# A change to a kernel

A Trainium2 kernel in Tile. Each change is traced through the code before it is run; then its result is given, and at the end why.

## The inputs

From the reference program:

~~~python
D_MODEL = 2048
BATCH = 1
SEQ = 512
DEPTH = 1
CHUNK = 64
MIX_WIDTH = D_MODEL
POOL_WIDTH = MIX_WIDTH // 2
POOL_WINDOWS = (2, 4, 8, 16)
POOL_GROUP = POOL_WIDTH // len(POOL_WINDOWS)
HGRN_WIDTH = MIX_WIDTH - POOL_WIDTH
HGRN_HEAD_DIM = 128
HGRN_HEADS = HGRN_WIDTH // HGRN_HEAD_DIM
IN_WIDTH = POOL_WIDTH + 4 * HGRN_WIDTH
D_FF = 4 * D_MODEL
EPS = 1e-6
kernel_name = "hybrid_pool_hgrn2_sandwich_block"
_drawn_inputs = setup_inputs
def setup_inputs(seed: int = 0) -> dict:
    key = jax.random.key(seed)
    ks = jax.random.split(key, 16)
    f32 = jnp.float32
    nrm = lambda k, s, sc: jax.random.normal(k, s, f32) * sc
    gain = lambda k, s: 1.0 + 0.05 * jax.random.normal(k, s, f32)
    return {
        "x": jax.random.normal(ks[0], (BATCH, SEQ, D_MODEL), f32),
        "w_in": nrm(ks[1], (DEPTH, D_MODEL, IN_WIDTH), D_MODEL ** -0.5),
        "pool_w": nrm(ks[2], (DEPTH, len(POOL_WINDOWS), POOL_GROUP, POOL_GROUP), POOL_GROUP ** -0.5),
        "pool_b": nrm(ks[3], (DEPTH, len(POOL_WINDOWS), POOL_GROUP), 0.02),
        "pool_scale": gain(ks[4], (DEPTH, POOL_WIDTH)),
        "lb_logits": nrm(ks[5], (DEPTH + 1, HGRN_WIDTH), 0.5),
        "hgrn_norm_w": gain(ks[6], (DEPTH, HGRN_WIDTH)),
        "w_out": nrm(ks[7], (DEPTH, MIX_WIDTH, D_MODEL), MIX_WIDTH ** -0.5),
        "norm_mix_pre": gain(ks[8], (DEPTH, D_MODEL)),
        "norm_mix_post": gain(ks[9], (DEPTH, D_MODEL)),
        "norm_mlp_pre": gain(ks[10], (DEPTH, D_MODEL)),
        "norm_mlp_post": gain(ks[11], (DEPTH, D_MODEL)),
        "w_mlp_in": nrm(ks[12], (DEPTH, D_MODEL, D_FF), D_MODEL ** -0.5),
        "w_mlp_out": nrm(ks[13], (DEPTH, D_FF, D_MODEL), D_FF ** -0.5),
    }
def setup_inputs(seed=0):
    import zlib
    import numpy as np
    out = dict(_drawn_inputs(seed))
    spreads = {}
    factors = {'pool_b': 5.34}
    for name, (base, spread) in spreads.items():
        noise = np.random.default_rng([zlib.crc32(name.encode()), seed]).standard_normal(out[name].shape)
        drawn = base * np.exp(spread * noise) if base else spread * noise
        out[name] = __import__('jax').numpy.asarray(drawn.astype(out[name].dtype))
    for name, factor in factors.items():
        out[name] = (out[name] * factor).astype(out[name].dtype)
    return out
~~~

## The kernel

This version passes the check below. Parts that the changes do not touch are left out, as marked.

~~~python
from contextlib import ExitStack
import concourse.bass as bass
import concourse.tile as tile
from concourse import mybir
from concourse.masks import make_identity
from concourse._compat import with_exitstack
F32 = mybir.dt.float32
F32R = mybir.dt.float32r
U32 = mybir.dt.uint32
AF = mybir.ActivationFunctionType
ALU = mybir.AluOpType
AX = mybir.AxisListType
PSUM = bass.MemoryType.PSUM
P = 128
T = 512
NT = T // P
D = 2048
DFF = 8192
# ... lines 19 to 23 left out
def hybrid_block(
    ctx: ExitStack,
# ... lines 26 to 37 left out
    norm_mlp_post: bass.AP,
    w_mlp_in: bass.AP,
    w_mlp_out: bass.AP,
    out: bass.AP,
):
    nc = tc.nc
    ctx.enter_context(tc.manual_schedule())
    x2d = x[0]
    out2d = out[0]
    w_in2 = w_in[0]
    w_out2 = w_out[0]
    w1 = w_mlp_in[0]
    w2 = w_mlp_out[0]
    const = ctx.enter_context(tc.tile_pool(name="const", bufs=1))
    small = ctx.enter_context(tc.tile_pool(name="small", bufs=2))
    pairs = ctx.enter_context(tc.tile_pool(name="pairs", bufs=6))
# ... lines 54 to 62 stand in the diff
    nc.gpsimd.memset(ones, 1.0)
    ones_r = const.tile([P, P], F32R, name="ones_r")
    nc.vector.tensor_copy(ones_r, ones)
    masks = {}
    for m in LEVELS[:-2]:
        nb = 64 // m
        mk = const.tile([P, nb, m], F32, name=f"mask{m}")
        nc.gpsimd.memset(mk, 1.0)
        nc.gpsimd.affine_select(out=mk, in_=mk, compare_op=ALU.is_ge, fill=0.0,
                                base=0, pattern=[[-2 * m, nb], [0, m]], channel_multiplier=1)
        nc.gpsimd.affine_select(out=mk, in_=mk, compare_op=ALU.is_ge, fill=0.0,
                                base=m - 1, pattern=[[2 * m, nb], [0, m]], channel_multiplier=-1)
        masks[m] = mk
    edge = {}
# ... lines 77 to 81 left out
    NV = 56
# ... lines 83 to 89 left out
    r0 = 0
    voff = {}
    for nm, ap in (("mpre", norm_mlp_pre), ("hnw", hgrn_norm_w),
                   ("pscale", pool_scale), ("lb0", lb_logits[0:1]), ("lb1", lb_logits[1:2])):
        n = ap.shape[1] // P
        nc.gpsimd.dma_start(vrows[r0:r0 + n, :], ap[0].rearrange("(r c) -> r c", c=P))
        voff[nm] = r0
        r0 += n
    nc.gpsimd.dma_start(vrows[r0:r0 + 8, :], pool_b[0].rearrange("g (r c) -> (g r) c", c=P))
    voff["pb"] = r0
    vec = const.tile([P, NV], F32, name="vec")
    def vcol(nm, i):
        return vec[:, voff[nm] + i:voff[nm] + i + 1]
    def vcols(nm, n):
        return vec[:, voff[nm]:voff[nm] + n]
    def rsqrt_tiny(dst, m_ap, n):
        s = small.tile([P, n], F32, name="rs_s")
        nc.scalar.activation(out=s, in_=m_ap, func=AF.Sqrt)
        nc.vector.reciprocal(out=dst, in_=s)
        t = small.tile([P, n], F32, name="rs_t")
        nc.vector.tensor_tensor(out=t, in0=dst, in1=dst, op=ALU.mult)
        nc.vector.tensor_tensor(out=t, in0=t, in1=m_ap, op=ALU.mult)
        nc.vector.tensor_scalar(out=t, in0=t, scalar1=-0.5, scalar2=1.5, op0=ALU.mult, op1=ALU.add)
        nc.vector.tensor_tensor(out=dst, in0=dst, in1=t, op=ALU.mult)
    def mean_eps(dst, ss, n):
        nc.vector.tensor_scalar(out=dst, in0=ss, scalar1=1.0 / n, scalar2=EPS, op0=ALU.mult, op1=ALU.add)
    def row_bcast(dst, col):
        dg = small.tile([P, NT, P], F32, tag="junk", name="rb_dg")
        nc.vector.tensor_tensor(out=dg, in0=ident.unsqueeze(1).to_broadcast([P, NT, P]),
                                in1=col.unsqueeze(2).to_broadcast([P, NT, P]), op=ALU.mult)
        yield 2
        ps = pss.tile([P, T], F32, tag="s", name="rb_ps")
        nc.tensor.matmul(ps, ones, dg.rearrange("p a b -> p (a b)"), start=True, stop=True)
        nc.scalar.copy(out=dst, in_=ps)
    class Clock:
        def __init__(self):
            self.tasks = []
        def add(self, gen, wait=0):
            self.tasks.append([wait, gen])
        def tick(self):
            for tk in list(self.tasks):
                if tk[0] > 0:
                    tk[0] -= 1
                if tk[0] == 0:
                    try:
                        tk[0] = next(tk[1])
                    except StopIteration:
                        self.tasks.remove(tk)
        def drain(self):
            while self.tasks:
                self.tick()
    clock = Clock()
# ... lines 142 to 148 stand in the diff
            return g
        next(g, None)
# ... lines 151 to 156 stand in the diff
        raw = wraw.tile([P, 4, 512], F32, tag="raw", name=f"wr{i}")
        src = ap[r:r + 512, c:c + 512].rearrange("(kt p) c -> p kt c", p=P)
        wtiles[i] = raw
        n = 4 // pieces
        for k in range(0, 4, n):
            nc.sync.dma_start(raw[:, k:k + n, :], src[:, k:k + n, :])
            yield
# ... lines 164 to 175 stand in the diff
            ks = slice(k, k + n)
            nc.scalar.copy(out=hi[:, ks, :], in_=raw[:, ks, :])
            nc.vector.tensor_tensor(out=lo[:, ks, :], in0=raw[:, ks, :], in1=hi[:, ks, :].bitcast(F32),
                                    op=ALU.subtract)
            if k + n < 4:
                yield
    def w_split(pieces=2):
# ... lines 183 to 191 stand in the diff
        i = unit_no[0]
        unit_no[0] += 1
        while wnext["split"] <= i:
            w_split()
            w_dma()
        return wtiles.pop(i)
    def block(bank, act, w, j, w_stationary, first, last, kts=range(4)):
        (ah, al), (wh, wl) = act, w
        js = slice(j * P, (j + 1) * P)
        for kt in kts:
            if w_stationary:
                ops = ((wh[:, kt, js], ah[:, kt, :]), (wh[:, kt, js], al[:, kt, :]),
                       (wl[:, kt, js], ah[:, kt, :]))
            else:
                ops = ((ah[:, kt, js], wh[:, kt, :]), (ah[:, kt, js], wl[:, kt, :]),
                       (al[:, kt, js], wh[:, kt, :]))
            for oi, (l, r) in enumerate(ops):
# ... lines 209 to 216 stand in the diff
            act = acts[ui]
            if banks is None:
                banks = new_banks(name)
            if feeder and ui == 0:
                sp = w_split_gen(4)
                feeder(0, 0)
                next(sp, None)
                w = take_unit()
                for kt in range(4):
                    if kt < 3:
                        feeder(0, kt + 1)
                        next(sp, None)
                    if kt == 2:
                        next(sp, None)
                        w_dma()
                        sp = w_split_gen(2)
                        next(sp, None)
                    for j in range(4):
                        block(banks[j], act, w, j, w_stationary, True, n == 1, kts=(kt,))
                    clock.tick()
                    if kt == 2:
                        next(sp, None)
                        w_dma()
                    if kt:
                        feeder(1, kt - 1)
                feeder(1, 3)
                continue
            w = take_unit()
            sp = w_split_gen(2)
            for j in range(4):
                block(banks[j], act, w, j, w_stationary, ui == 0, ui == n - 1)
                if ui == n - 1:
                    evac(j, banks[j])
                if feeder and ui < n - 1:
                    feeder(ui + 1, j)
                if j < 2:
                    next(sp, None)
                    if j == 1:
                        w_dma()
                clock.tick()
        if merge:
            ws = []
            for _ in range(merge):
                if wnext["split"] <= unit_no[0]:
                    w_split(4)
                    w_dma()
                ws.append(take_unit())
            if banks is None:
                banks = new_banks(name)
            for j in range(4):
                for k in range(merge):
                    ui = n - merge + k
                    block(banks[j], acts[ui], ws[k], j, w_stationary, ui == 0, ui == n - 1)
# ... lines 270 to 275 stand in the diff
        for u in range(4):
            wlist.append((w_in2, u * 512, c * 512))
    mix_rows = (1024, 0, 1536, 512)
    for n in range(4):
# ... lines 280 to 296 stand in the diff
    rbc = const.tile([P, T], F32, name="rbc")
    hg = tc.tile_pool(name="hg", bufs=1)
    hgp = hg.__enter__()
    xts = []
    for u in range(4):
        xt = hgp.tile([P, NT, 512], F32, tag=("Q", "K", "V", "ST")[u], name=f"xt{u}")
        src = x2d[:, u * 512:(u + 1) * 512].rearrange("(t p) c -> p t c", p=P)
        xts.append(xt)
        if u == 0:
            first_w = w_dma(4)
            for k in range(4):
                nc.sync.dma_start(xt[:, :, k * P:(k + 1) * P], src[:, :, k * P:(k + 1) * P])
                next(first_w, None)
        else:
            nc.sync.dma_start(xt, src)
        if u == 1:
            w_dma()
    def keep_warm(n):
        ps = pss.tile([P, P], F32, tag="s", name="warm_ps")
        for _ in range(n):
            nc.tensor.matmul(ps, ident, ones, start=True, stop=True)
    keep_warm(6)
    npre = const.tile([P, 16], F32, name="npre")
    pps = pss.tile([P, 512], F32, tag="s", name="pps")
    nc.tensor.transpose(out=pps[:, :16], in_=prow, identity=ident[:16, :16])
    nc.vector.tensor_copy(npre, pps[:, :16])
    def vec_task():
        vps = pss.tile([P, 512], F32, tag="s", name="vps")
        nc.tensor.transpose(out=vps[:, :NV], in_=vrows, identity=ident[:NV, :NV])
        nc.vector.tensor_copy(vec, vps[:, :NV])
        yield 1
    def feed(pair, kt, srcs, gain):
        ph, pl = pair
        ps = pss.tile([P, 512], F32, tag="s", name="fps")
        for t in range(NT):
            nc.tensor.transpose(out=ps[:, t * P:(t + 1) * P], in_=srcs[t], identity=ident)
        nc.scalar.activation(out=ph[:, kt, :], in_=ps, func=AF.Copy, scale=gain)
        nc.vector.scalar_tensor_tensor(out=pl[:, kt, :], in0=ps, scalar=gain, in1=ph[:, kt, :].bitcast(F32),
                                       op0=ALU.mult, op1=ALU.subtract)
    def feed_x(u, kt):
        feed(xT[u], kt, [xts[u][:, t, kt * P:(kt + 1) * P] for t in range(NT)], npre[:, u * 4 + kt:u * 4 + kt + 1])
    def norm1_task():
        for u in range(4):
            for t in range(NT):
                junk = small.tile([P, 512], F32, tag="junk", name="junk")
                nc.scalar.activation(out=junk, in_=xts[u][:, t, :], func=AF.Square,
                                     accum_out=ss_x[:, t, u:u + 1])
# ... lines 344 to 368 left out
    def pool_chunk(c, tags):
        st = {}
        UW = PAD + T
        def evac(j, bank):
            if j == 0:
                st["U"] = hgp.tile([P, 4, UW], F32, tag=tags[0], name=f"pu{c}")
                nc.gpsimd.memset(st["U"][:, :, 0:PAD], 0.0)
                st["pw"] = hgp.tile([P, 2, 2, 256], F32, tag="ST", name=f"pw{c}")
                nc.sync.dma_start(st["pw"], pool_w[0, 2 * c:2 * c + 2].rearrange("g (ct p) o -> p g ct o", p=P))
            nc.vector.tensor_tensor(out=st["U"][:, j, PAD:], in0=bank, in1=rbc, op=ALU.mult)
        def task():
            U = st["U"]
            A = hgp.tile([P, 4, UW], F32, tag=tags[1], name=f"pa{c}")
            B = hgp.tile([P, 4, UW], F32, tag=tags[2], name=f"pb{c}")
            def add(dst, src, sh, lo, sl):
                nc.vector.tensor_tensor(out=dst[:, sl, lo:], in0=src[:, sl, lo:], in1=src[:, sl, lo - sh:UW - sh],
                                        op=ALU.add)
# ... lines 386 to 396 left out
            def split(g, sl, s):
# ... lines 398 to 440 left out
    class Hgrn:
# ... lines 442 to 479 left out
                pr = small.tile([P, 512], F32, tag="junk", name="pr")
# ... lines 481 to 533 left out
        def merge(self, m, hp, ps):
            nb = 64 // m
            dst = self.ST[:, 2 * hp:2 * hp + 2].rearrange("p h w (b two i) -> p (h w) b two i", two=2, i=m)
            src = ps.rearrange("p (x b i) -> p x b i", b=nb, i=m)
# ... lines 538 to 541 left out
            else:
                mk = masks[m].bitcast(U32).unsqueeze(1).to_broadcast([P, 8, nb, m])
                nc.vector.copy_predicated(dst[:, :, :, 1, :], mk, src)
        def states(self):
            self.S = []
            kts = {}
            for h in range(5):
                if h < 4:
                    tp = pss.tile([P, NT, P], F32, tag="s", name="ktps")
# ... lines 551 to 554 left out
                if h:
# ... lines 556 to 560 left out
                    S = hgp.tile([P, 3, P], F32, tag=f"S{g}", name=f"S{self.c}_{g}")
# ... lines 562 to 568 left out
        def outputs(self):
            c = self.c
            ssh = small.tile([P, 4, NT], F32, name="ssh")
            for h in range(4):
                hs = slice(h * P, (h + 1) * P)
# ... lines 574 to 580 left out
                sq = small.tile([P, 512], F32, tag="junk", name="junk")
# ... lines 582 to 589 left out
            ph, pl = new_pair(f"mh{c}")
# ... lines 591 to 596 left out
            for h in range(4):
                ps = pss.tile([P, 512], F32, tag="s", name="ops")
                for w in range(NT):
                    nc.tensor.transpose(out=ps[:, w * P:(w + 1) * P], in_=self.G[:, w, h * P:(h + 1) * P],
                                        identity=ident)
                g = vcol("hnw", 4 * c + h)
                nc.scalar.activation(out=ph[:, h, :], in_=ps, func=AF.Copy, scale=g)
                nc.vector.scalar_tensor_tensor(out=pl[:, h, :], in0=ps, scalar=g, in1=ph[:, h, :].bitcast(F32),
                                               op0=ALU.mult, op1=ALU.subtract)
                yield 1
# ... lines 607 to 615 left out
    def chain(*gens):
        for g in gens:
            yield from g()
    clock.add(norm1_task(), 3)
    clock.add(vec_task(), 9)
    clock.add(lower_bound_task(), 14)
    for ci, c in enumerate(proj_order):
        gemm_group(f"pj{c}", xT, c not in (V0, V1, G0, G1), evacs[c],
                   feeder=feed_x if ci == 0 else None)
        if c == U0:
            clock.add(pt0(), 1)
        elif c == U1:
            clock.add(pt1(), 1)
        elif c in (F0, F1):
            clock.add(hgr[c == F1].gates(), 1)
        elif c in (G0, G1):
            clock.add(hgr[c == G1].outputs(), 1)
    class MixActs:
        order = (("h", 0), ("p", 0), ("h", 1), ("p", 1))
        def __len__(self):
            return 4
        def __getitem__(self, i):
            return mixp[self.order[i]]
    ss_m = const.tile([P, NT, 4], F32, name="ss_m")
# ... lines 640 to 649 stand in the diff
    def row_rstd(t):
        ss = small.tile([P, 1], F32, name="sst")
        m = small.tile([P, 1], F32, name="msq")
        y = small.tile([P, 1], F32, name="rt_y")
        r = small.tile([P, 1], F32, name="rt")
        nc.vector.tensor_reduce(out=ss, in_=ss_m[:, t, :], axis=AX.X, op=ALU.add)
        nc.scalar.activation(out=y, in_=ss, func=AF.Sqrt, scale=1.0 / D, bias=eps_t)
        mean_eps(m, ss, D)
        nc.vector.reciprocal(out=y, in_=y)
# ... lines 659 to 704 stand in the diff
                late_pools()
            yv = late["Y"][t][:, n * 512:(n + 1) * 512]
            junk = small.tile([P, 512], F32, tag="junk", name="junk")
            nc.scalar.activation(out=junk, in_=bank, func=AF.Square, accum_out=ss_m[:, t, n:n + 1])
            nc.vector.tensor_tensor(out=yv, in0=bank, in1=late["wpost"][:, n * 512:(n + 1) * 512], op=ALU.mult)
# ... lines 710 to 789 stand in the diff
    import numpy as np
    import concourse.bacc as bacc
    from concourse.bass_utils import run_bass_kernel_spmd
    nc = bacc.Bacc("TRN2", target_bir_lowering=False, num_devices=1)
    arrays, args = {}, []
    for name in _INS:
        a = np.ascontiguousarray(inputs[name])
        arrays[f"in_{name}"] = a
        args.append(nc.dram_tensor(f"in_{name}", a.shape, mybir.dt.from_np(a.dtype), kind="ExternalInput").ap())
    args.append(nc.dram_tensor("out_0", (1, T, D), F32, kind="ExternalOutput").ap())
    with tile.TileContext(nc) as tc:
        hybrid_block(tc, *args)
    r = run_bass_kernel_spmd(nc, [arrays], core_ids=[0])
    return r.results[0]["out_0"]
~~~

## The check

Each version is built for the chip and then run in the instruction-level simulator with its race detector on. The run must end, and the outputs must be finite and agree with the reference within bounds. A version can fail by a data race, a semaphore race, a deadlock, NaN or inf, wrong values, a read of memory that it has not written, or a refusal by the build. The simulator fills memory that was never written with NaN and refuses most reads of bytes that still belong to an earlier tile. Tile gives a tile its slot at its first write; tiles of one tag take their slots in the order in which the code first writes them, while other ready work may be reordered; a deadlock over slots is found when the kernel is built.

## Change 1, to the kernel above

~~~diff
--- before.py
+++ after.py
@@ -54,9 +54,11 @@
     wraw = ctx.enter_context(tc.tile_pool(name="wraw", bufs=2))
     wspl = ctx.enter_context(tc.tile_pool(name="wspl", bufs=2))
     dram = ctx.enter_context(tc.tile_pool(name="dram", bufs=1, space=bass.MemoryType.DRAM))
-    psg = ctx.enter_context(tc.tile_pool(name="psg", bufs=4, space=PSUM))
-    pss = ctx.enter_context(tc.tile_pool(name="pss", bufs=4, space=PSUM))
+    psg = ctx.enter_context(tc.tile_pool(name="psg", bufs=2, space=PSUM))
+    pss_pool = tc.tile_pool(name="pss", bufs=4, space=PSUM)
+    pss = pss_pool.__enter__()
     x2_dram = dram.tile([T, D], F32, name="x2_dram")
+    h1_dram = dram.tile([DFF // 512, 2, P, 4, 256], F32, name="h1_dram")
     ident = const.tile([P, P], F32, name="ident")
     make_identity(nc, ident)
     ones = const.tile([P, P], F32, name="ones")
@@ -142,7 +144,7 @@
     wlist = []
     wtiles = {}
     wnext = {"dma": 0, "split": 0}
-    w_home = {}
+    behind = {"dma": [], "split": []}
     def w_dma(pieces=1):
         g = w_dma_gen(pieces)
         if pieces > 1:
@@ -151,6 +153,8 @@
     def w_dma_gen(pieces):
         i = wnext["dma"]
         if i >= len(wlist):
+            if behind["dma"]:
+                behind["dma"].pop(0)()
             return
         wnext["dma"] += 1
         ap, r, c = wlist[i]
@@ -164,12 +168,13 @@
     def w_split_gen(pieces):
         i = wnext["split"]
         if i >= len(wlist):
+            if behind["split"]:
+                yield from behind["split"].pop(0)()
             return
         wnext["split"] += 1
         raw = wtiles[i]
-        pool, th, tl = w_home.get(i, (wspl, "hi", "lo"))
-        hi = pool.tile([P, 4, 512], F32R, tag=th, name=f"wh{i}")
-        lo = pool.tile([P, 4, 512], F32R, tag=tl, name=f"wl{i}")
+        hi = wspl.tile([P, 4, 512], F32R, tag="hi", name=f"wh{i}")
+        lo = wspl.tile([P, 4, 512], F32R, tag="lo", name=f"wl{i}")
         wtiles[i] = (hi, lo)
         n = 4 // pieces
         for k in range(0, 4, n):
@@ -183,9 +188,8 @@
         for _ in w_split_gen(pieces):
             pass
     def new_pair(nm):
-        h = pairs.tile([P, 4, 512], F32R, tag="ph", name=nm + "h")
-        l = pairs.tile([P, 4, 512], F32R, tag="pl", name=nm + "l")
-        return h, l
+        t = pairs.tile([P, 2, 4, 512], F32R, tag="pp", name=nm)
+        return t[:, 0], t[:, 1]
     unit_no = [0]
     late = {}
     def take_unit():
@@ -209,8 +213,9 @@
                 nc.tensor.matmul(bank, l, r, start=first and kt == 0 and oi == 0,
                                  stop=last and kt == 3 and oi == 2)
     def new_banks(name):
-        return [psg.tile([P, 512], F32, tag="g", name=f"{name}_{j}") for j in range(4)]
-    def gemm_group(name, acts, w_stationary, evac, feeder=None, merge=0):
+        g = [psg.tile([P, 2, 512], F32, tag="g", name=f"{name}_{j}") for j in range(2)]
+        return [g[j // 2][:, j % 2] for j in range(4)]
+    def gemm_group(name, acts, w_stationary, evac, feeder=None, merge=0, during=None):
         banks = None
         n = len(acts)
         for ui in range(n - merge):
@@ -270,6 +275,8 @@
                     if ui == n - 1:
                         evac(j, banks[j])
                     clock.tick()
+                    if during:
+                        during(j, k)
     U0, U1, Q0, Q1, F0, F1, V0, V1, G0, G1 = range(10)
     proj_order = (U0, F0, Q0, V0, G0, F1, Q1, V1, G1, U1)
     for c in proj_order:
@@ -280,17 +287,6 @@
         for r in mix_rows:
             wlist.append((w_out2, r, n * 512))
     NC = DFF // 512
-    def add_in(c):
-        for u in range(4):
-            wlist.append((w1, u * 512, c * 512))
-    add_in(0)
-    for c in range(NC):
-        if c + 1 < NC:
-            add_in(c + 1)
-        for n in range(4):
-            if c == NC - 1:
-                w_home[len(wlist)] = (pairs, "ph", "pl")
-            wlist.append((w2, c * 512, n * 512))
     xT = [new_pair(f"xT{u}") for u in range(4)]
     ss_x = const.tile([P, NT, 4], F32, name="ss_x")
     rstd1 = const.tile([P, NT], F32, name="rstd1")
@@ -640,10 +636,11 @@
     def late_pools():
         clock.drain()
         hg.__exit__(None, None, None)
-        yp = ctx.enter_context(tc.tile_pool(name="yp", bufs=1))
-        tp2 = ctx.enter_context(tc.tile_pool(name="tp2", bufs=2))
-        late["tp2"] = tp2
-        late["Y"] = [yp.tile([P, D], F32, name=f"Y{t}") for t in range(NT)]
+        yp = ctx.enter_context(tc.tile_pool(name="yp", bufs=2))
+        tp2 = ctx.enter_context(tc.tile_pool(name="tp2", bufs=3))
+        late["tp2"], late["yp"] = tp2, yp
+        ys = [yp.tile([P, 2, D], F32, tag="Y", name=f"Y{k}") for k in range(2)]
+        late["Y"] = [ys[t // 2][:, t % 2, :] for t in range(NT)]
         late["wpost"] = tp2.tile([P, D], F32, tag="big", bufs=1, name="wpost")
         nc.gpsimd.dma_start(late["wpost"], norm_mix_post[0:1, :].broadcast_to([P, D]))
         nc.scalar.mul(late["wpost"], late["wpost"], -0.5)
@@ -659,46 +656,43 @@
         nc.vector.scalar_tensor_tensor(out=r, in0=y, scalar=m, in1=y, op0=ALU.mult, op1=ALU.mult)
         nc.vector.scalar_tensor_tensor(out=r, in0=r, scalar=3.0, in1=y, op0=ALU.subtract, op1=ALU.mult)
         return r
-    h2 = []
     ss2 = const.tile([P, NT, 4], F32, name="ss2")
     rstd2 = const.tile([P, NT], F32, name="rstd2")
     def residual_task(t):
         Y = late["Y"]
-        if t == 0:
-            h2.extend(new_pair(f"h2{u}") for u in range(4))
         rt = row_rstd(t)
         for u in range(4):
             us = slice(u * 512, (u + 1) * 512)
             yv = Y[t][:, us]
             nc.vector.scalar_tensor_tensor(out=yv, in0=yv, scalar=rt, in1=late["xr", t][:, us],
                                            op0=ALU.mult, op1=ALU.add)
-            if t == 3:
-                yield 1
+            if t >= 2 and u == 1:
+                yield 2
         nc.gpsimd.dma_start(x2_dram[t * P:(t + 1) * P, :], Y[t])
-        if t < 3:
+        if t < 2:
             yield 3
             row_square(t)
-    def feed_h(u, kt):
-        Y = late["Y"]
-        c = u * 512 + kt * P
-        feed(h2[u], kt, [Y[t][:, c:c + P] for t in range(NT)], vcol("mpre", u * 4 + kt))
     def row_square(t):
         for u in range(4):
             junk = small.tile([P, 512], F32, tag="junk", name="junk")
             nc.scalar.activation(out=junk, in_=late["Y"][t][:, u * 512:(u + 1) * 512], func=AF.Square,
                                  accum_out=ss2[:, t, u:u + 1])
     def norm2_task():
-        row_square(3)
-        yield 1
+        for t in (2, 3):
+            row_square(t)
+            yield 1
         ssr = small.tile([P, NT], F32, name="ssr")
         nc.vector.tensor_reduce(out=ssr, in_=ss2, axis=AX.X, op=ALU.add)
         mean_eps(ssr, ssr, D)
         rsqrt_tiny(rstd2, ssr, NT)
         yield from row_bcast(rbc, rstd2)
-    def load_xr(t):
-        xr = pairs.tile([P, D], F32, tag="ph" if t < 2 else "pl", name=f"xr{t}")
-        nc.gpsimd.dma_start(xr, x2d[t * P:(t + 1) * P, :])
-        late["xr", t] = xr
+        late["rbc2"] = True
+    def load_xr(i):
+        xr = pairs.tile([P, 2, D], F32, tag="pp", name=f"xr{i}")
+        for k in range(2):
+            t = 2 * i + k
+            nc.gpsimd.dma_start(xr[:, k], x2d[t * P:(t + 1) * P, :])
+            late["xr", t] = xr[:, k]
     def evac_mix(n):
         def f(t, bank):
             if n == 0 and t == 0:
@@ -710,80 +704,407 @@
             if n == 3:
                 clock.add(residual_task(t), 0)
         return f
+    NP = DFF // 1024
+    ORDER = (1, 2, 5, 3, 6, 7, 4)
+    slots = [(g, i, q) for g in range(2 * NP) for i in ORDER for q in range(2)]
+    X, YZ, HI, LO, A = {}, {}, {}, {}, {}
+    def w_block(g, a, b, q):
+        if g < NP:
+            w, r0, c0 = w1, (2 * (a - 1) + q) * 512, (2 * g + b - 1) * 512
+        else:
+            w, r0, c0 = w2, (2 * (g - NP) + a - 1) * 512, (2 * q + b - 1) * 512
+        return w[r0:r0 + 512, c0:c0 + 512].rearrange("(kt p) c -> p kt c", p=P)
+    def load_x(x):
+        if x < 4 * NP:
+            nc.sync.dma_start(X[x % 3], w_block(x // 2, 1, 1, x % 2))
+    def load_yz(n):
+        if n < 8 * NP:
+            g, k = divmod(n, 4)
+            nc.sync.dma_start(YZ[n % 2], w_block(g, 2, 1 + k // 2, k % 2))
+    def split_gen(k):
+        if k >= len(slots):
+            return
+        g, i, q = slots[k]
+        x, n = 2 * g + q, 4 * g + q + (0 if i == 2 else 2)
+        raw, hi, lo = X[x % 3] if i in (1, 5, 6, 4) else YZ[n % 2], HI[k % 2], LO[k % 2]
+        for h in range(2):
+            ks = slice(2 * h, 2 * h + 2)
+            nc.scalar.copy(out=hi[:, ks, :], in_=raw[:, ks, :])
+            nc.vector.tensor_tensor(out=lo[:, ks, :], in0=raw[:, ks, :], in1=hi[:, ks, :].bitcast(F32),
+                                    op=ALU.subtract)
+            if h == 0:
+                yield
+        more = {1: (1, 2), 5: (2, 2), 6: (2, 1), 3: (1, 2)}.get(i)
+        if more:
+            nc.gpsimd.dma_start(raw, w_block(g, *more, q), accum_op=ALU.add)
+        elif i == 4:
+            load_x(x + 3)
+        else:
+            load_yz(n + 2)
+    def w_split_all(k):
+        for _ in split_gen(k):
+            pass
+    def begin_x(x):
+        X[x] = wraw.tile([P, 4, 512], F32, tag="raw", name=f"X{x}")
+        load_x(x)
+    def new_act(i, pool=None, tag="pp"):
+        A[i] = (pool or pairs).tile([P, 2, 8, 256], F32R, tag=tag, name=f"a{i}")
+    def split_in(i, q, src, neg=False):
+        a = A[i][:, :, 4 * q:4 * q + 4]
+        if neg:
+            nc.scalar.activation(out=a[:, 0], in_=src, func=AF.Copy, scale=-1.0)
+            nc.vector.scalar_tensor_tensor(out=a[:, 1], in0=src, scalar=-1.0, in1=a[:, 0].bitcast(F32),
+                                           op0=ALU.mult, op1=ALU.subtract)
+        else:
+            nc.scalar.copy(out=a[:, 0], in_=src)
+            nc.vector.tensor_tensor(out=a[:, 1], in0=src, in1=a[:, 0].bitcast(F32), op=ALU.subtract)
+    def to_sum(dst, src, op):
+        nc.vector.tensor_tensor(out=dst, in0=dst, in1=src, op=op)
+    RM = {}
+    def raw_in(tp, kh, q):
+        if (tp, kh) == (2, 2):
+            if q not in RM:
+                RM[q] = tp2.tile([P, 4, 256], F32, tag="tmp", bufs=3, name=f"A22{q}")
+            return RM[q]
+        return RM[tp, kh][:, 4 * q:4 * q + 4]
+    def feed_in(tp, u, engine):
+        dst = raw_in(tp, 1 + u // 2, u % 2)
+        for k2 in range(2):
+            ps = pss.tile([P, 2, 256], F32, tag="s", name="fps")
+            for k in range(2):
+                c = u * 512 + (2 * k2 + k) * P
+                for t in range(2):
+                    nc.tensor.transpose(out=ps[:, k, t * P:(t + 1) * P],
+                                        in_=late["Y"][2 * tp - 2 + t][:, c:c + P], identity=ident)
+            g0 = u * 4 + 2 * k2
+            if engine == "act":
+                for k in range(2):
+                    nc.scalar.activation(out=dst[:, 2 * k2 + k], in_=ps[:, k], func=AF.Copy,
+                                         scale=vcol("mpre", g0 + k))
+            else:
+                gain = vec[:, voff["mpre"] + g0:voff["mpre"] + g0 + 2].unsqueeze(2).to_broadcast([P, 2, 256])
+                nc.vector.tensor_tensor(out=dst[:, 2 * k2:2 * k2 + 2], in0=ps, in1=gain, op=ALU.mult)
+    def during_mix(j, k):
+        if (j, k) == (2, 1):
+            for x in range(2):
+                if x not in X:
+                    begin_x(x)
+            yx = pairs.tile([P, 2, 2048], F32, tag="pp", name="YX")
+            X[2], YZ[1] = (yx[:, h].rearrange("p (a b) -> p a b", a=4) for h in range(2))
+            ru = pairs.tile([P, 2, 8, 256], F32, tag="pp", name="RU")
+            RM[1, 1] = yx[:, 0].rearrange("p (a b) -> p a b", a=8)
+            RM[2, 1], RM[1, 2] = ru[:, 0], ru[:, 1]
+            load_yz(1)
+            new_act(1)
+            feed_in(1, 0, "act")
+            split_in(1, 0, raw_in(1, 1, 0))
+        elif (j, k) == (3, 0):
+            HI[0] = wspl.tile([P, 4, 512], F32R, tag="hi", name="mh0")
+            LO[0] = wspl.tile([P, 4, 512], F32R, tag="lo", name="ml0")
+            w_split_all(0)
+    behind["dma"] = [lambda: begin_x(0), lambda: begin_x(1)]
     for n in range(4):
         if n == 2:
-            for t in range(NT):
-                load_xr(t)
-        gemm_group(f"om{n}", MixActs(), False, evac_mix(n), merge=2 if n == 3 else 0)
-    clock.add(norm2_task(), 4)
-    keep_warm(12)
-    h1 = {}
-    def evac_in(c):
-        def f(j, bank):
-            if j == 0:
-                h1[c] = new_pair(f"h1_{c}")
-            ph, pl = h1[c]
-            r = late["tp2"].tile([P, 512], F32, tag="tmp", bufs=2, name="r")
-            nc.vector.scalar_tensor_tensor(out=r, in0=bank, scalar=0.0, in1=rbc, op0=ALU.max, op1=ALU.mult)
-            nc.scalar.activation(out=r, in_=r, func=AF.Square)
-            nc.scalar.copy(out=ph[:, j, :], in_=r)
-            nc.vector.tensor_tensor(out=pl[:, j, :], in0=r, in1=ph[:, j, :].bitcast(F32), op=ALU.subtract)
-        return f
-    def evac_out(c, n):
-        def f(t, bank):
-            yv = late["Y"][t][:, n * 512:(n + 1) * 512]
-            if c == 0:
-                nc.scalar.copy(out=yv, in_=bank)
+            load_xr(0)
+            load_xr(1)
+        last = n == 3
+        gemm_group(f"om{n}", MixActs(), False, evac_mix(n), merge=2 if last else 0,
+                   during=during_mix if last else None)
+    tp2, yp = late["tp2"], late["yp"]
+    YZ[0] = tp2.tile([P, 4, 512], F32, tag="big", bufs=1, name="YZ0")
+    load_yz(0)
+    HI[1] = wspl.tile([P, 4, 512], F32R, tag="hi", name="mh1")
+    LO[1] = wspl.tile([P, 4, 512], F32R, tag="lo", name="ml1")
+    ps_in = [psg.tile([P, 2, 512], F32, tag="g", name=f"mi{k}") for k in range(2)]
+    PA, PG = ps_in[0:1], ps_in[1:2]
+    def spl(i, q, tp, kh, neg=False):
+        return lambda: split_in(i, q, raw_in(tp, kh, q), neg)
+    def acc(dst, src, op, q):
+        return lambda: to_sum(raw_in(*dst, q), raw_in(*src, q), op)
+    def s7(q):
+        return acc((1, 1), (2, 1), ALU.subtract, q)
+    def s1(q):
+        return acc((2, 1), (2, 2), ALU.subtract, q)
+    def s2(q):
+        return acc((2, 2), (1, 1), ALU.add, q)
+    def s3(q):
+        return acc((1, 2), (2, 2), ALU.subtract, q)
+    def feed_step(tp, u, engine):
+        return lambda: feed_in(tp, u, engine)
+    plan = {
+        0: ([feed_step(1, 1, "act"), spl(1, 1, 1, 1)], [feed_step(1, 2, "dve")]),
+        1: ([lambda: new_act(2), spl(2, 0, 1, 2)], [feed_step(1, 3, "act")]),
+        2: ([spl(2, 1, 1, 2), feed_step(2, 0, "dve")], [feed_step(2, 2, "act"), s7(0)]),
+        3: ([lambda: new_act(5), s1(0), spl(5, 0, 2, 1), feed_step(2, 1, "dve")], [feed_step(2, 3, "act"), s7(1)]),
+        4: ([s1(1), spl(5, 1, 2, 1), lambda: new_act(4), spl(4, 0, 2, 2)], [s2(0), s3(0)]),
+        5: ([lambda: new_act(6, yp, "Y"), spl(6, 0, 2, 2, True), lambda: new_act(3, yp, "Y"), spl(3, 0, 1, 2)],
+            [spl(4, 1, 2, 2), s2(1), s3(1)]),
+        6: ([spl(3, 1, 1, 2)], [spl(6, 1, 2, 2, True), lambda: clock.add(norm2_task(), 0)]),
+        8: ([lambda: new_act(7), spl(7, 0, 1, 1)], []),
+        9: ([spl(7, 1, 1, 1)], []),
+        10: ([lambda: load_x(2)], []),
+    }
+    def products_in(k, hook):
+        g, i, q = slots[k]
+        main = PA if i in (1, 6, 7, 4) else PG
+        a, hi, lo = A[i], HI[k % 2], LO[k % 2]
+        first = i in (1, 2, 5) and q == 0
+        mk = [(m, kt) for m in range(4) for kt in range(4)]
+        if k == 0:
+            mk.sort(key=lambda x: x[1])
+        for n, (m, kt) in enumerate(mk):
+            r = a[:, :, 4 * q + kt]
+            ms = slice(m * P, (m + 1) * P)
+            st, sp = first and kt == 0, q == 1 and kt == 3
+            if g:
+                o = main[m // 2][:, m % 2].rearrange("p (a b) -> p a b", a=2)
+                nc.tensor.matmul(o, hi[:, kt, ms], r, start=st, stop=False, skip_group_check=True)
+                nc.tensor.matmul(o[:, 0], lo[:, kt, ms], r[:, 0], start=False, stop=sp, skip_group_check=True)
             else:
-                nc.vector.tensor_tensor(out=yv, in0=yv, in1=bank, op=ALU.add)
-        return f
-    gemm_group("mi0", h2, True, evac_in(0), feeder=feed_h)
-    for c in range(NC - 1):
-        gemm_group(f"mi{c + 1}", h2, True, evac_in(c + 1))
-        for n in range(4):
-            gemm_group(f"mo{c}_{n}", [h1[c]], False, evac_out(c, n))
-    c = NC - 1
-    tp2, Y = late["tp2"], late["Y"]
-    wpost2 = tp2.tile([P, D], F32, tag="big", bufs=1, name="wpost2")
-    nc.gpsimd.dma_start(wpost2, norm_mlp_post[0:1, :].broadcast_to([P, D]))
-    nc.scalar.mul(wpost2, wpost2, -0.5)
-    ws = [take_unit() for _ in range(4)]
-    xr = []
-    for t in range(3):
-        if t < 2:
-            xr.append(pairs.tile([P, D], F32, tag=("ph", "pl")[t], name=f"xs{t}"))
-        else:
-            xr.append(tp2.tile([P, D], F32, tag="xr", bufs=1, name=f"xs{t}"))
-        nc.sync.dma_start(xr[t], x2_dram[t * P:(t + 1) * P, :])
-    for t in range(NT):
-        if t == 3:
-            xr.append(pairs.tile([P, D], F32, tag="ph", name="xs3"))
-            nc.sync.dma_start(xr[3], x2_dram[3 * P:4 * P, :])
-            yw = pairs.tile([P, D], F32, tag="pl", name="yw")
-        banks = new_banks(f"mo{c}_{t}")
-        for n in range(4):
-            block(banks[n], h1[c], ws[n], t, False, True, True)
-            us = slice(n * 512, (n + 1) * 512)
-            if t:
-                if n == 0:
-                    rt = row_rstd(t - 1)
-                yv = Y[t - 1][:, us]
-                nc.vector.scalar_tensor_tensor(out=yv, in0=yv, scalar=rt, in1=wpost2[:, us],
-                                               op0=ALU.mult, op1=ALU.mult)
-                nc.gpsimd.tensor_tensor(out=yv, in0=yv, in1=xr[t - 1][:, us], op=ALU.add)
-                nc.sync.dma_start(out2d[(t - 1) * P:t * P, us], yv)
-            yv = Y[t][:, us]
-            nc.vector.tensor_tensor(out=yv, in0=yv, in1=banks[n], op=ALU.add)
-            junk = small.tile([P, 512], F32, tag="junk", name="junk")
-            nc.scalar.activation(out=junk, in_=yv, func=AF.Square, accum_out=ss_m[:, t, n:n + 1])
-            if t == 3:
-                nc.vector.tensor_tensor(out=yw[:, us], in0=yv, in1=wpost2[:, us], op=ALU.mult)
-    rt = row_rstd(3)
-    for n in range(4):
-        us = slice(n * 512, (n + 1) * 512)
-        nc.vector.scalar_tensor_tensor(out=Y[3][:, us], in0=yw[:, us], scalar=rt, in1=xr[3][:, us],
-                                       op0=ALU.mult, op1=ALU.add)
-        nc.sync.dma_start(out2d[3 * P:4 * P, us], Y[3][:, us])
+                o = main[0][:, m // 2, (m % 2) * 256:(m % 2) * 256 + 256]
+                for oi, (l, x) in enumerate(((hi, 0), (hi, 1), (lo, 0))):
+                    nc.tensor.matmul(o, l[:, kt, ms], r[:, x], start=st and oi == 0 and m % 2 == 0,
+                                     stop=sp and oi == 2, skip_group_check=True)
+            if n % 4 == 3:
+                hook(n // 4)
+    tmp = {}
+    def new_tmp(i):
+        tmp[i] = tp2.tile([P, 4, 256], F32, tag="tmp", bufs=3, name=f"t{i}")
+    def finish_in(i, tp, c):
+        t = tmp[i]
+        rb = rbc[:, (tp - 1) * 256:tp * 256].unsqueeze(1).to_broadcast([P, 4, 256])
+        nc.vector.scalar_tensor_tensor(out=t, in0=t, scalar=0.0, in1=rb, op0=ALU.max, op1=ALU.mult)
+        nc.scalar.activation(out=t, in_=t, func=AF.Square)
+        nc.gpsimd.dma_start(h1_dram[c, tp - 1], t)
+    def evac_in(k, h):
+        g, i, q = slots[k]
+        if q == 0:
+            return
+        def half(banks, s_):
+            if s_ is None:
+                return banks[0][:, h].rearrange("p (a b) -> p a b", a=2)
+            return banks[h][:, :, s_ * 256:(s_ + 1) * 256]
+        def add(j, banks, sign=ALU.add, parts=(0, 1)):
+            t = tmp[j][:, 2 * h:2 * h + 2]
+            for s_ in (parts if g else (None,)):
+                nc.vector.tensor_tensor(out=t, in0=t, in1=half(banks, s_), op=sign)
+        def take(j, banks):
+            nc.scalar.copy(out=tmp[j][:, 2 * h:2 * h + 2], in_=half(banks, 0 if g else None))
+            if g:
+                add(j, banks, parts=(1,))
+        if h == 0 and i in (1, 5, 6, 4):
+            new_tmp(i)
+        if i == 1:
+            take(1, PA)
+        elif i == 2:
+            add(1, PG)
+        elif i == 5:
+            take(5, PG)
+        elif i == 6:
+            take(6, PA)
+            t = tmp[6][:, 2 * h:2 * h + 2]
+            nc.vector.tensor_tensor(out=t, in0=half(PG, 0 if g else None), in1=t, op=ALU.subtract)
+            if g:
+                add(6, PG, parts=(1,))
+        elif i == 7:
+            add(5, PA, ALU.subtract)
+        elif i == 4:
+            take(4, PA)
+        if h == 1:
+            if i == 2:
+                ends.append(lambda: finish_in(1, 1, 2 * g))
+            elif i == 6:
+                ends.append(lambda: finish_in(6, 1, 2 * g + 1))
+            elif i == 7:
+                ends.append(lambda: finish_in(5, 2, 2 * g + 1))
+            elif i == 4:
+                ends.append(lambda: finish_in(4, 2, 2 * g))
+    ends = []
+    M = {}
+    n_in = 14 * NP
+    last_in = n_in - 14
+    def begin_out(d):
+        if d == 1:
+            M["r"] = pairs.tile([P, 2, 2, 4, 256], F32, tag="pp", name="r")
+            load_r(0)
+        elif d == 3:
+            M["12"] = pairs.tile([P, 2, 2, 4, 256], F32R, tag="pp", name="o12")
+            AO[1], AO[2] = M["12"][:, 0], M["12"][:, 1]
+        elif d == 5:
+            M["y1"] = yp.tile([P, 2, D], F32, tag="Y", name="YT1")
+        elif d == 7:
+            t = pairs.tile([P, 2, 2, 4, 256], F32R, tag="pp", name="o53")
+            AO[5], AO[3] = t[:, 0], t[:, 1]
+        elif d == 9:
+            t = pairs.tile([P, 2, 2, 4, 256], F32R, tag="pp", name="o67")
+            AO[6], AO[7] = t[:, 0], t[:, 1]
+        elif d == 11:
+            M["y2"] = pairs.tile([P, 2, D], F32, tag="pp", name="YT2")
+        elif d == 13:
+            t = pairs.tile([P, 2, 2, 4, 256], F32R, tag="pp", name="o4")
+            AO[4] = t[:, 0]
+    AO = {}
+    def load_r(p):
+        if p < NP:
+            for h in range(2):
+                nc.sync.dma_start(M["r"][:, h].rearrange("p a j t -> p a (j t)"),
+                                  h1_dram[2 * p + h].rearrange("a p j t -> p a (j t)"))
+    def r_block(tp, kh):
+        return M["r"][:, kh - 1, tp - 1]
+    def split_a(i, src):
+        a = AO[i]
+        nc.scalar.copy(out=a[:, 0], in_=src)
+        nc.vector.tensor_tensor(out=a[:, 1], in0=src, in1=a[:, 0].bitcast(F32), op=ALU.subtract)
+    SO = {}
+    def sum_a(dst, a, b, op):
+        if dst not in SO:
+            SO[dst] = tp2.tile([P, 4, 256], F32, tag="tmp", bufs=3, name=f"S{dst}")
+        nc.vector.tensor_tensor(out=SO[dst], in0=a if a is not None else SO[1 - dst],
+                                in1=b if b is not None else SO[1 - dst], op=op)
+    def act_steps(p):
+        return [
+            (1, 2, lambda: split_a(1, r_block(1, 1))),
+            (2, 4, lambda: split_a(2, r_block(1, 2))),
+            (0, 0, lambda: sum_a(0, r_block(2, 1), r_block(2, 2), ALU.subtract)),
+            (5, 6, lambda: split_a(5, SO[0])),
+            (0, 0, lambda: sum_a(1, None, r_block(1, 1), ALU.subtract)),
+            (0, 0, lambda: sum_a(0, r_block(1, 2), None, ALU.add)),
+            (3, 8, lambda: split_a(3, SO[0])),
+            (6, 10, lambda: split_a(6, SO[1])),
+            (0, 0, lambda: sum_a(1, r_block(1, 1), r_block(2, 1), ALU.subtract)),
+            (7, 12, lambda: split_a(7, SO[1])),
+            (4, 14, lambda: (split_a(4, r_block(2, 2)), load_r(p + 1))),
+        ]
+    pend = []
+    for p in range(NP):
+        for n, (i, free, f) in enumerate(act_steps(p)):
+            pend.append((p, i, f, n_in + 14 * p + max(free - 14, -8 + n)))
+    ready = set()
+    def run_pend(k, most=2):
+        for _ in range(most):
+            if pend and pend[0][3] <= k:
+                p, i, f, _at = pend.pop(0)
+                f()
+                if i:
+                    ready.add((p, i))
+    for k in range(n_in):
+        g = slots[k][0]
+        before, amid = plan.get(k, ([], []))
+        def hook(n):
+            if n == 0:
+                while ends and "rbc2" in late:
+                    ends.pop(0)()
+            if n == 1:
+                for f in amid:
+                    f()
+                evac_in(k, 0)
+        w_split_all(k + 1)
+        for f in before:
+            f()
+        products_in(k, hook)
+        evac_in(k, 1)
+        run_pend(k, 1)
+        clock.tick()
+        if k >= last_in:
+            begin_out(k - last_in)
+        if k == 13:
+            assert "rbc2" in late
+            pss_pool.__exit__(None, None, None)
+            psm = ctx.enter_context(tc.tile_pool(name="psm", bufs=1, space=PSUM, reuse_waits="tile"))
+            ps_mo = [psm.tile([P, 2, 512], F32, name=f"mo{q}") for q in range(2)]
+            PA, PG = ps_in[::-1], ps_mo
+    while ends:
+        ends.pop(0)()
+    al, ga = ps_mo, ps_in[::-1]
+    def products(k):
+        g, i, q = slots[k]
+        bank = (al if i in (1, 6, 7, 4) else ga)[q]
+        a, hi, lo = AO[i], HI[k % 2], LO[k % 2]
+        hk = [(h, kt) for kt in range(4) for h in range(2)]
+        if k == len(slots) - 1:
+            hk.sort()
+        for h, kt in hk:
+            ts = slice(h * P, (h + 1) * P)
+            for oi, (l, r) in enumerate(((0, hi), (0, lo), (1, hi))):
+                nc.tensor.matmul(bank[:, h, :], a[:, l, kt, ts], r[:, kt, :],
+                                 start=i in (1, 2, 5) and kt == 0 and oi == 0,
+                                 stop=kt == 3 and oi == 2, skip_group_check=True)
+    TARGET = {1: (1, 1, 1), 2: (1, 1, 1), 5: (2, 2, 1), 3: (1, 2, 1), 6: (1, 2, -1), 7: (2, 2, -1), 4: (2, 1, 1)}
+    FIRST, LAST = (1, 5, 3, 4), (2, 6, 7, 4)
+    def y_rows(t):
+        return M["y1" if t < 2 else "y2"][:, t % 2]
+    def evac_out(k):
+        g, i, q = slots[k]
+        bank = (al if i in (1, 6, 7, 4) else ga)[q]
+        tp, b, sign = TARGET[i]
+        n = 2 * q + b - 1
+        cs = slice(n * 512, (n + 1) * 512)
+        yv = M["y1" if tp == 1 else "y2"][:, :, cs]
+        if g == NP and i in FIRST:
+            nc.scalar.copy(out=yv, in_=bank)
+            return
+        final = g == 2 * NP - 1 and i in LAST
+        end = k == len(slots) - 1
+        parts = [slice(h, h + 1) for h in range(2)] if end else [slice(0, 2)]
+        for hs in parts:
+            nc.vector.tensor_tensor(out=yv[:, hs], in0=yv[:, hs], in1=bank[:, hs],
+                                    op=ALU.add if sign > 0 else ALU.subtract)
+            if not final:
+                continue
+            for h in range(hs.start, hs.stop):
+                t = 2 * tp - 2 + h
+                junk = small.tile([P, 512], F32, tag="junk", name="junk")
+                nc.scalar.activation(out=junk, in_=yv[:, h], func=AF.Square, accum_out=ss_m[:, t, n:n + 1])
+            if end:
+                yw = M["yw"][:, hs]
+            else:
+                yw = yv
+            wp = M["wpost"][:, cs].unsqueeze(1).to_broadcast([P, hs.stop - hs.start, 512])
+            nc.vector.tensor_tensor(out=yw if end else yw[:, hs], in0=yv[:, hs], in1=wp, op=ALU.mult)
+            if end:
+                for f in finish_steps(2 + hs.start):
+                    f()
+    def finish_steps(t):
+        rt = []
+        y = y_rows(t)
+        def part(c0, c1):
+            src = M["yw"][:, t % 2] if t >= 2 and c0 == 1024 else y[:, c0:c1]
+            nc.vector.scalar_tensor_tensor(out=y[:, c0:c1], in0=src, scalar=rt[0], in1=M["xs", t][:, c0:c1],
+                                           op0=ALU.mult, op1=ALU.add)
+            nc.sync.dma_start(out2d[t * P:(t + 1) * P, c0:c1], y[:, c0:c1])
+        return [lambda: (rt.append(row_rstd(t)), part(0, 1024)), lambda: part(1024, 1536), lambda: part(1536, 2048)]
+    def load_xs(t, tl):
+        M["xs", t] = tl
+        nc.sync.dma_start(tl, x2_dram[t * P:(t + 1) * P, :])
+    def flat(tl):
+        return tl.rearrange("p a b c -> p (a b c)")
+    base = len(slots) - 14
+    steps = []
+    for k in range(n_in, len(slots)):
+        g, i, q = slots[k]
+        assert (g - NP, i) in ready
+        products(k)
+        w_split_all(k + 1)
+        run_pend(k)
+        d = k - base
+        if d == -1:
+            M["wpost"] = X[2].rearrange("p a b -> p (a b)")
+            nc.sync.dma_start(M["wpost"], norm_mlp_post[0:1, :].broadcast_to([P, D]))
+        elif d == 0:
+            nc.scalar.mul(M["wpost"], M["wpost"], -0.5)
+        elif d == 4:
+            assert not pend
+            xa, xb = M["r"], M["12"].bitcast(F32)
+            for t in range(4):
+                load_xs(t, flat((xa if t < 2 else xb)[:, t % 2]))
+            M["yw"] = tp2.tile([P, 2, 512], F32, tag="tmp", bufs=3, name="yw")
+        evac_out(k)
+        if d == 9:
+            for t in range(2):
+                steps.extend(finish_steps(t))
+        for _ in range(2):
+            if steps and d < 13:
+                steps.pop(0)()
 _INS = ['x', 'w_in', 'pool_w', 'pool_b', 'pool_scale', 'lb_logits', 'hgrn_norm_w', 'w_out',
         'norm_mix_pre', 'norm_mix_post', 'norm_mlp_pre', 'norm_mlp_post', 'w_mlp_in', 'w_mlp_out']
 def kernel(**inputs):
~~~

### Trace

1. The hunks in order.
   - Pools: `psg` goes to 2 buffers of two banks each. `pss` gets its own handle. `h1_dram` is new.
   - Weight stream: `w_home` goes, and `behind` lets the end of `wlist` start new loads.
   - `new_pair`: one 16 KiB tile of tag "pp" replaces an 8 KiB "ph" plus an 8 KiB "pl". `pairs` keeps `bufs=6`.
   - `new_banks` and `gemm_group`: two-bank tiles and a `during` callback.
   - `wlist`: the MLP units are removed.
   - `late_pools`: `yp` has `bufs=2`, with tag "Y" tiles of 16 KiB. `tp2` has 3 buffers.
   - Residual, norm and `load_xr`: `xr` becomes two "pp" tiles, and the norm of rows 2 and 3 moves later.
   - MLP: replaced by seven block products per 2×2 block, first into `h1_dram`, then into `YT1` and `YT2`. New tiles use tags "pp", "Y", "tmp", "big", "raw", "hi" and "lo".

2. PSUM space. `psg` holds 2×2 = 4 banks and `pss` 4, which makes 8. After k = 13 `pss` closes and `psm` takes two tiles of 2 banks, again 8. The Trainium skill gives 8 banks of 2 KiB, so this fits.

3. Written bits when g = 0. Two m blocks share a bank, in column halves. `start=st and oi == 0 and m % 2 == 0` clears the bank once. The odd m then finds its bits clear and overwrites, which is the skill's PSUM idiom for two groups in disjoint columns. In the k = 0 order (kt outermost) m = 0 still precedes m = 1, so this closes. For g ≥ 1 each m has its own bank.

4. Is the block algebra right?
   - The weight operands, from `more`, are: 1: B11; 5: B11+B12; 6: B11+B12+B22; 4: the sum of all four; 2: B21; 3: B22; 7: B22+B12.
   - The activations in the first phase are: 5: A21−A22; 7: A11−A21; 6: −(A11+A22−A21); 3: A12−(A11+A22−A21); 1, 2 and 4: A11, A12 and A22.
   - With signs absorbed this is Winograd's form: C11 = p1+p2, C12 = p5+p3−p1−p6, C22 = p5−p1−p6−p7, C21 = p1+p6+p7+p4.
   - `evac_in` forms exactly these: tmp6 = PG − PA, tmp5 −= PA, and tmp4 = PA after product 4. The targets in `finish_in` match. The values close.

5. The weight buffers. `X[x % 3]` is reloaded by `load_x(x + 3)` after product 4's split. `YZ[n % 2]` is reloaded by `load_yz(n + 2)` after the splits for 2 and 7. `X[2]` shares `yx[:, 0]` with RM[1,1], whose last read is `spl(7, 1, 1, 1)` at k = 9, and `load_x(2)` comes at k = 10. The accumulating DMAs are issued from `nc.gpsimd`, as the DMA page requires, and Tile orders them after the split's reads. This closes.

6. The "pp" slots around the mix. xr0 and xr1 plus four mix pairs make 6. At `(j, k) == (2, 1)` of om3 the first two mix units are finished, so YX and a1 take their slots. xr0's last reads are in `residual_task(1)`, run at the j = 1 tick, so RU, first written at k = 0, takes that slot. Then a2, a5 and a4 take the slots of the last two mix pairs and xr1. Held now: YX, RU, a1, a2, a5, a4 = 6. At k = 8 a7 comes. RU's last reads are `spl(5, 1, 2, 1)` at k = 4 and `spl(3, 1, 1, 2)` at k = 6, so a7 takes RU's slot. This closes with six full: YX, a7, a1, a2, a5, a4.

7. The "Y" slots in the first phase. a6 and a3 are written at k = 5 into `yp`, whose two slots hold Y0 and Y1. Yet `norm2_task`, which reads Y[2] and Y[3] through `row_square`, is added only at k = 6. Does a3 wait for a later reader? Yes, in code order. However, those squares depend only on the residual, `ss2` and "junk" tiles, so they are ready work that may be placed earlier. Whether `tc.manual_schedule()` permits that is not in the printed lines. The point stays open as a possible slot deadlock.

8. The "pp" slots in the second phase. `begin_out` makes these tiles:
   - r (d = 1) takes a1's slot, since product 1 of the last g ends at d = 1.
   - o12 (d = 3) takes a2's slot.
   - YT1 (d = 5) comes from `yp`, tag "Y".
   - o53 (d = 7) takes a5's slot.
   - o67 (d = 9) takes a7's slot, free after d = 11. Its first write is later.
   - YT2: `M["y2"] = pairs.tile([P, 2, D], F32, tag="pp", name="YT2")`.
   - o4 (d = 13): again `pairs`, tag "pp".

   That is r, o12, o53, o67, YT2 and o4, six new tiles. The slots that come free are those of a1, a2, a5, a7 and a4, five.

9. Is YX released in time to be the sixth? No. Its halves are `X[2]` and `YZ[1]`, used in every g of both phases. At d = −1 `M["wpost"]` is `X[2]`, read by the final evacuations. So seven live tiles want six slots.

10. Is any other one released early?
    - r is reloaded by `load_r(p + 1)` for each p and read again through `xa = M["r"]`.
    - o12 holds AO[1] and AO[2] for every p and is then reused as `xb`.
    - o53, o67 and o4 are read by `products` for all 8 values of g − NP.
    - YT2 is read until the last output store.

    None ends before the others begin. Meanwhile `yp` holds only YT1 once a3 and a6 end, so one of its slots stays unused; that does not help a "pp" tile.

11. Which one blocks? With n_in = 14·8 = 112, `split_a(4, ...)` is due at 112 + max(0, −8+10) = 114. YT2's first write is the copy in `evac_out` for product 5 (tp = 2), at k = 116. So o4 takes the last slot, and YT2's first write waits for a release. The next product into that bank, `ga[0]` at k = 118 (product 3), must wait for the evacuation, and YT2's later adds need the copy. The tiles that hold slots are released only after all their accessors. Among these are r's and o12's final reads in `finish_steps`, which use `row_rstd` and `M["yw"]` and so need YT2's own values. The same holds for wpost in YX. o53, o67 and o4 serve products of all eight blocks, whose banks must be evacuated into YT2 before reuse. Reordering therefore breaks no link of this cycle. If YT2 came first, o4 would block likewise: product 4 of the first block would never get its operand.

12. Weighing. The arithmetic, PSUM flags and weight buffers close. The order of a3 and the row squares on "Y" is a possible slot deadlock. The seven "pp" tiles against `bufs=6` block on every schedule, and such a cycle over slots is found when the kernel is built, before any value is computed. The forecast is a deadlock.

Verdict before the run: it deadlocks (chance of passing: 4 in 100).

### Result

The version deadlocked.

~~~text
DeadlockException: Deadlock detected!
Tile a3_5082 (needed by I-5083, InstTensorCopy from kernel.py::759) is waiting for a slot of tag 'Y' of pool 'yp' (bufs=2); all of that tag's slots are held by Y1_3804, a6_5079.
If the tiles on a line above must be live at the same time, raise bufs= for their tag or give some of them another tag.
  line 1121, in kernel: with tile.TileContext(nc) as tc:
~~~

## Trying a fix

Step 7 found it: at k = 5 `a3` needs the slot of `Y1`, while `a6` holds the other of `bufs=2`. Both late `row_square` calls must precede k = 5. The seven "pp" tiles of steps 8 to 11 remain, so `YT2` moves to `yp`'s idle slot.

~~~diff
--- before.py
+++ after.py
@@ -835,10 +835,11 @@
         0: ([feed_step(1, 1, "act"), spl(1, 1, 1, 1)], [feed_step(1, 2, "dve")]),
         1: ([lambda: new_act(2), spl(2, 0, 1, 2)], [feed_step(1, 3, "act")]),
-        2: ([spl(2, 1, 1, 2), feed_step(2, 0, "dve")], [feed_step(2, 2, "act"), s7(0)]),
+        2: ([spl(2, 1, 1, 2), feed_step(2, 0, "dve")],
+            [feed_step(2, 2, "act"), s7(0), lambda: clock.add(norm2_task(), 0)]),
         3: ([lambda: new_act(5), s1(0), spl(5, 0, 2, 1), feed_step(2, 1, "dve")], [feed_step(2, 3, "act"), s7(1)]),
         4: ([s1(1), spl(5, 1, 2, 1), lambda: new_act(4), spl(4, 0, 2, 2)], [s2(0), s3(0)]),
         5: ([lambda: new_act(6, yp, "Y"), spl(6, 0, 2, 2, True), lambda: new_act(3, yp, "Y"), spl(3, 0, 1, 2)],
             [spl(4, 1, 2, 2), s2(1), s3(1)]),
-        6: ([spl(3, 1, 1, 2)], [spl(6, 1, 2, 2, True), lambda: clock.add(norm2_task(), 0)]),
+        6: ([spl(3, 1, 1, 2)], [spl(6, 1, 2, 2, True)]),
         8: ([lambda: new_act(7), spl(7, 0, 1, 1)], []),
         9: ([spl(7, 1, 1, 1)], []),
@@ -940,5 +941,5 @@
             AO[6], AO[7] = t[:, 0], t[:, 1]
         elif d == 11:
-            M["y2"] = pairs.tile([P, 2, D], F32, tag="pp", name="YT2")
+            M["y2"] = yp.tile([P, 2, D], F32, tag="Y", name="YT2")
         elif d == 13:
             t = pairs.tile([P, 2, 2, 4, 256], F32R, tag="pp", name="o4")
~~~

`residual_task(3)` ends at k = 1, the squares run at the ticks of k = 2 and 3, and `feed_in` last reads `Y1` at k = 3, so `a3` gets its slot. `rbc2` comes at k = 6, before the assert. `YT1` and `YT2` follow `a3` and `a6`; "pp" then holds six tiles. The earlier `finish_in` only frees "tmp" sooner. A later fault hidden behind the build error is the remaining risk. Chance of passing: 77 in 100.

The patched version passed the check.

The run confirms both repairs together; the `YT2` hunk was not tested alone, and nothing was run on a chip. The patch cures the fault and gives up the norm's later place and `YT2`'s place in `pairs`. "must precede k = 5" is too strict: the squares need only precede `a3`'s first write, and the message also offers more buffers or another tag. "only frees "tmp" sooner" is false: `finish_in`'s arithmetic and `h1_dram` stores move earlier too.

## Why change 1 failed

The rule, with which the message agrees, is that a slot passes on only after the old tile's last accessor. With `ctx.enter_context(tc.manual_schedule())` in force, a reader issued after the new tile's first write likely stays behind it. Before the change `yp` had one tile per name `Y{t}`, and no later tile took their slots, so late readers blocked nothing.

On a chip. The build stops while the instructions are being ordered, so no program exists and nothing reaches a chip.

The trace in hindsight. The forecast was right, but by another cause: steps 8 to 11 decided it on seven "pp" tiles in six slots. That count holds in the code, but it lies later and no run met it; the patched version lacks it, since `YT2` lives in `yp`. Two details on the way to it are false. In step 9, `X[2]` is not used in every g: `x % 3` skips it when g is a multiple of 3, though `YZ[1]` is used in every g and keeps YX live. In step 11, r's final reads in `finish_steps` are for t < 2 and use `YT1`, neither `M["yw"]` nor `YT2`; what keeps r live is that later products reuse banks which must first be evacuated into `YT2`.

Step 7 met the real place and left it open. Its words "they are ready work that may be placed earlier" did not hold here: the squares were not placed ahead of `a3`, and the build stopped with `Y1` held. Step 12's "possible slot deadlock" was too weak, for this is the one that was met first.

To carry over. When a change reuses a slot, list every reader of the old tile, including those in delayed clock tasks, and check that each can run before the new tile's first write. Under a manual schedule the safe course is to issue each of them before that write.
